# A change to a kernel

A Trainium2 kernel in raw Bass for eight cores. Each change is traced through the code before it is run; then its result is given, and at the end why.

## The inputs

From the reference program:

~~~python
D_MODEL = 1024
BATCH = 8
SEQ = 2048
DEPTH = 1
N_MEM = 256
EPS = 1e-6
MLA_HEADS = 8
MLA_NOPE = 64
MLA_ROPE = 32
MLA_V = 64
MLA_Q_RANK = 384
MLA_KV_RANK = 256
ROPE_THETA = 10000.0
Q_BLOCK = 128
GLA_HEADS = 4
GLA_DK = 64
GLA_DV = 128
GLA_GATE_RANK = 16
GLA_TAU = 16.0
GLA_CHUNK = 64
X_HEADS = 4
X_DH = 128
D_FF = 2816
N_BRANCH = 3
IN_WIDTHS = (MLA_Q_RANK, MLA_KV_RANK, MLA_ROPE,
             GLA_HEADS * GLA_DK, GLA_HEADS * GLA_DK, GLA_HEADS * GLA_DV, GLA_GATE_RANK, GLA_HEADS * GLA_DV,
             X_HEADS * X_DH,
             N_BRANCH * D_MODEL)
D_IN = (MLA_Q_RANK + MLA_KV_RANK + MLA_ROPE + 2 * GLA_HEADS * GLA_DK + 2 * GLA_HEADS * GLA_DV
        + GLA_GATE_RANK + X_HEADS * X_DH + N_BRANCH * D_MODEL)
kernel_name = "hybrid_mla_gla_xattn_macaron"
def setup_inputs(seed: int = 0) -> dict:
    key = jax.random.key(seed)
    ks = iter(jax.random.split(key, 40))
    L, D, F = DEPTH, D_MODEL, D_FF
    def w(shape, fan_in):
        return jax.random.normal(next(ks), shape, jnp.float32) * (fan_in ** -0.5)
    def gain(shape):
        return 1.0 + 0.05 * jax.random.normal(next(ks), shape, jnp.float32)
    def bias(shape, s=0.1):
        return s * jax.random.normal(next(ks), shape, jnp.float32)
    x = jax.random.normal(next(ks), (BATCH, SEQ, D), jnp.float32)
    mem = jax.random.normal(next(ks), (BATCH, N_MEM, D), jnp.float32)
    start = jax.random.randint(next(ks), (BATCH, 1), 0, 4096, dtype=jnp.int32)
    positions = (start + jnp.arange(SEQ, dtype=jnp.int32)[None, :]).astype(jnp.int32)
    return {
        "x": x, "mem": mem, "positions": positions,
        "ffn1_norm": gain((L, D)), "ffn1_wg": w((L, D, F), D), "ffn1_wu": w((L, D, F), D), "ffn1_wd": w((L, F, D), F),
        "mix_norm": gain((L, D)), "mem_norm": gain((L, D)),
        "w_in": w((L, D, D_IN), D), "gate_bias": bias((L, N_BRANCH, D)),
        "mla_q_norm": gain((L, MLA_Q_RANK)),
        "mla_w_uq": w((L, MLA_Q_RANK, MLA_HEADS * (MLA_NOPE + MLA_ROPE)), MLA_Q_RANK),
        "mla_kv_norm": gain((L, MLA_KV_RANK)),
        "mla_w_ukv": w((L, MLA_KV_RANK, MLA_HEADS * (MLA_NOPE + MLA_V)), MLA_KV_RANK),
        "mla_w_o": w((L, MLA_HEADS * MLA_V, D), MLA_HEADS * MLA_V),
        "gla_w_a2": w((L, GLA_GATE_RANK, GLA_HEADS * GLA_DK), GLA_GATE_RANK),
        "gla_b_a": bias((L, GLA_HEADS * GLA_DK)),
        "gla_o_norm": gain((L, GLA_DV)),
        "gla_w_o": w((L, GLA_HEADS * GLA_DV, D), GLA_HEADS * GLA_DV),
        "x_w_kv": w((L, D, 2 * X_HEADS * X_DH), D),
        "x_w_o": w((L, X_HEADS * X_DH, D), X_HEADS * X_DH),
        "w_out": w((L, D, D), D),
        "ffn2_norm": gain((L, D)), "ffn2_wg": w((L, D, F), D), "ffn2_wu": w((L, D, F), D), "ffn2_wd": w((L, F, D), F),
        "final_norm": gain((D,)),
    }
~~~

## The kernel

This version passes the check below. Parts that the changes do not touch are left out, as marked.

~~~python
import math
import numpy as np
import concourse.bass as bass
import concourse.mybir as mybir
from concourse.bass_utils import run_bass_kernel_spmd
F32 = mybir.dt.float32
BF16 = mybir.dt.bfloat16
I32 = mybir.dt.int32
AF = mybir.ActivationFunctionType
ALU = mybir.AluOpType
D = 1024
S = 2048
NMEM = 256
DFF = 2816
EPS = 1e-6
TT = 512
NT = S // TT
ND = DFF // 128
V_F1, V_MIX, V_F2, V_FIN, V_MEM, V_GB, V_QN, V_KVN, V_ON, V_IF, V_PH, V_SG, V_BA = (
    0, 8, 16, 24, 32, 40, 64, 67, 69, 70, 71, 72, 73)
V_SEL = 75
NV = 78
MB = {}
# ... lines 24 to 28 left out
NMB = len(MB)
PARTS = ((0, 4), (4, 3), (7, 4), (11, 4), (15, 3), (18, 4))
WIDE = ((0, 6), (6, 6), (12, 6), (18, 4))
JOINT = {1: (0, 1, 2)}
CLOSING = (0, 1, 2)
FILL_NORMS = (("u", 3), ("z", 0), ("z", 1), ("z", 2))
MZ_END = (3, 0, 1)
NRING = 7
def norm_steps(w, t):
    return [("sq", w, t, c) for c in range(8)] + [("on", w, t)] + [("nm", w, t, c) for c in range(8)]
def down_steps(f, s, t):
    return [("dn", f, s, c, t) for c in range(8)]
def joint(pace, f, side):
    for s in range(1, len(PARTS) - 1):
        base, ns = PARTS[s]
        for j in range(base, base + ns):
            for t in JOINT[f]:
                pace.put(("gu", f, j, t))
                for x in side[:1]:
                    pace.all(x)
                side = side[1:]
        for t in JOINT[f]:
            pace.all(down_steps(f, s, t))
    assert not side
def closing_runs(f, w, order):
    s = len(PARTS) - 1
    base, ns = PARTS[s]
    return ([("gu", f, j, t) for t in order for j in range(base, base + ns)], [x for t in order for x in down_steps(f, s, t)],
            [x for t in order for x in norm_steps(w, t)])
def wide_steps(f, t):
    o = []
    for s, (base, ns) in enumerate(WIDE):
        o += [("gx", f, j, t) for j in range(base, base + ns)]
        if (f, t) != (2, 3) or s < len(WIDE) - 1:
            o += [("dx", f, s, c, t) for c in range(8)]
    return o
def ffn1_steps(pace):
    ns = PARTS[0][1]
    for c in range(8):
        pace.all([("xa", 0, c), ("xo", 0, c)])
    pace.all([("xr", 0)] + [("gw", j, 0) for j in range(3)])
    for c in range(8):
        pace.all([("xa", 1, c), ("xo", 1, c)])
    pace.all([("xr", 1), ("gw", 3, 0)])
    x2 = [[("xa", 2, c), ("xo", 2, c)] for c in range(8)]
    n, d = [[("xn", t, c) for c in range(8)] for t in range(2)], [down_steps(1, 0, t) for t in range(2)]
    for x in [[("gw", 0, 1), ("gw", 1, 1)], *x2[0:4], [("gw", 2, 1)], *x2[4:8], [("xr", 2), ("gw", 3, 1)], n[0][0:4],
              [("nm", "x", 2, c) for c in range(8)], d[0][0:4], [("gu", 1, 0, 2)]]:
        pace.all(x)
    pace.weave([[("gu", 1, j, 2) for j in range(1, ns)]], [n[0][4:8] + d[0][4:8] + n[1] + d[1]])
    pace.all(down_steps(1, 0, 2))
    joint(pace, 1, side_steps())
def side_steps():
    x3 = norm_steps("x", 3)
    rope = [[[("rope", t)], [("rope1", t)], [("rope2", t)]] for t in range(NT)]
    o = [[("const", 0)], [("const", 1)], [], *rope[0], *rope[1]]
    o += [[("mq", i), ("mq", i + 1)] for i in (0, 2)] + [[("mo",)], [], [("mn",)], []]
    o += [[("mk", h), ("mk", h + 1)] for h in (0, 2)] + [[("mv", a, b) for a in range(2) for b in range(2)]]
    o += [x for c in range(8) for x in ([x3[c]], [])[:1 + c % 2]]
    return o + [[x3[8]], x3[9:11], x3[11:13], x3[13:15], x3[15:17]] + rope[2] + rope[3]
def proj_steps(t):
    return ([("kv", t, 3), ("kv", t, 4), ("ls", t, "kv"), ("tl", t), ("kv", t, 0), ("kv", t, 1), ("lo", t, "kv"), ("kv", t, 2),
             ("ls", t, "q")]
            + [("uk", t, j) for j in range(2)] + [("lo", t, "q")] + [("uk", t, j) for j in (2, 3)] + [("uv", t, i) for i in range(4)])
def query_steps(t, heads):
    return [("q", t, h) for h in heads]
def gates_steps(t):
    return ([("gv", t, 0), ("ga", t), ("gv", t, 1), ("gv", t, 2), ("ge", t), ("gv", t, 3)]
            + [("gq", t, p) for p in range(2)] + [("gk", t, p) for p in range(2)] + [("kt", t)])
def chunk_steps(t):
    o = [("cha", t, 0), ("chd", t, 0)]
    for i in range(4):
        o.append(("cho", t, i))
        if i < 3:
            o.append(("cha", t, i + 1))
        o.append(("chn", t, i))
        if i < 3:
            o.append(("chd", t, i + 1))
    return o
def cross_steps(t):
    return [x for i in range(4) for x in (("xq", t, i), ("xs", t, i, 0), ("xs", t, i, 1), ("xv", t, i))]
def merge_steps(t):
    return ([("gr", t, h) for h in range(4)]
            + [("mz", t, cg, b, c2) for cg in range(4) for b in (2, 1, 0) for c2 in range(2)])
def out_steps(t):
    return [("out", t, c) for c in range(8)]
def head_steps(t, h):
    o = []
    for k in range(4 * t):
        o.append(("sc", t, h, k))
        if k >= 2:
            o.append(("pv", t, h, k - 2))
    for g in range(3):
        o.append(("dg", t, h, g))
        if t and g < 2:
            o.append(("pv", t, h, 4 * t - 2 + g))
    return o, [("pv", t, h, 4 * t + d) for d in (0, 1, 3, 2)]
def attention_steps(t):
    o, behind = [], []
    for h in range(8):
        a, b = head_steps(t, h)
        o += a[:2] + behind + a[2:]
        behind = b + [("nrm", t, h)]
    return o + behind
# ... lines 133 to 158 left out
OPS = {"xa": "cS", "xr": "le", "xn": "L", "gu": "sL", "gw": "LsLL", "gx": "tLL", "dn": "L", "dx": "L", "sq": "cL", "on": "le", "nm": "L", "const": "M" * 8,
# ... lines 160 to 163 left out
LENGTH = {"S": 0.25, "M": 0.45, "L": 0.69, "X": 1.3}
TABLES = {"e": {"exp", "ln"}, "l": {"ln"}, "t": {"exp", "silu"}, "s": {"silu"}, "n": {"silu"}}
COLUMN, ACT_OP, TABLE_LOAD = 0.2155, 0.62, 1.3
def root_step(w, t):
    return ("xr", t) if (w, t) == ("x", 2) else ("on", w, t)
# ... lines 169 to 185 left out
def needs(step):
# ... lines 187 to 211 left out
        before = {(1, 3): ("nm", "x", 3, 7), (2, 0): ("nm", "u", 3, 7), (2, 1): ("nm", "z", 0, 7), (2, 2): ("nm", "z", 1, 7)}.get((t, i))
        part = [s for s, (base, _ns) in enumerate(WIDE) if base <= step[2]][-1]
        return [("nm", "x" if t == 1 else "n", i, 7)] + ([before] if before else []) + ([("dx", 2, part - 2, 7, 3)] if (t, i) == (2, 3) and part >= 2 else [])
    if k in ("dn", "dx"):
        base, ns = (PARTS if k == "dn" else WIDE)[step[2]]
        s0 = k == "dn" and t == 1 and step[2] == 0 and i < 2
        return [("gw", 3, i) if s0 else ("gu" if k == "dn" else "gx", t, base + ns - 1, i)] + ({("dx", 1, 3): [("nm", "u", 1, 7)], ("dx", 2, 1): [("nm", "z", 0, 7), ("nm", "n", 1, 7)],
                                                                                                 ("dx", 2, 2): [("nm", "z", 1, 7), ("nm", "n", 2, 7)]}.get((k, t, i), []))
    if k == "ge":
        return [("ga", t), ("lo", t, "q")]
    if k == "kv":
        return [("nm", "u", t, 7)] + ([("out", t - 1, 7), ("nm", "n", t - 1, 3)] if t else []) + ([("gx", 2, ND - 1, 0)] if t == 3 else [])
    if k == "gv" and i == 0:
        return [("lo", t, "q")]
# ... lines 226 to 236 left out
        return [("cha", t, i)] + ([("chd", t, i - 1), ("q", t, 7)] if i else [])
    if k == "chn":
        return [("cho", t, i)] + ([("mz", t - 1, 3, 1, 1)] if t else [("dn", 1, len(PARTS) - 1, 7, 0)])
    if k == "xs":
        return [("xq", t, step[2])]
    if k == "xv":
        return [("xs", t, i, 1)] + ([("mz", t - 1, 3, 2, 1)] if t else [])
    if k == "gr":
        return [("chn", t, 3), ("xv", t, 3), ("nm", "u", t, 7)]
    if k == "mz":
        return [[("nrm", t, 7), ("gr", t, 3)], [("gr", t, 3)], [("xv", t, 3), ("gr", t, 3)]][step[3]]
    if k == "out":
        return [("mz", t, 3, 0, 1)] + ([("dx", 1, len(WIDE) - 1, 7, 3)] if t == 3 else [])
    if k == "sq":
        w, t = step[1:3]
        full, wide = ("dn", len(PARTS) - 1), ("dx", len(WIDE) - 1)
        if w == "n":
            return [("out", t, i)]
        if w == "x":
            return []
        kind, last = wide if (w, t) in FILL_NORMS else full
        return [(kind, 1 if w == "u" else 2, last, i, t)]
    return []
DELAY = {("dx", 1, 0, 0, 3): (("nm", "u", 1, 7), 12.0), ("dx", 2, 0, 0, 1): (("nm", "z", 0, 7), 14.0),
         ("dx", 2, 0, 0, 2): (("nm", "z", 1, 7), 14.0), ("kv", 3, 3): (("gx", 2, ND - 1, 0), 6.0)}
ARRIVAL = {("xa", 0): 8.0, ("gw", 0, 0): 13.0, ("xa", 1): 25.0, ("xa", 2): 40.0}
HELD = {("gx", 1, 18, 3): ("out", 0, 7), ("gx", 2, 18, 0): ("out", 1, 7)}
NEVER = 1e9
USES = {"xw": 2, "cq": 2, "ukv": 8, "uq": 4, "gv": 4, "gq": 2, "gk": 2, "xq": 2, "gr": 2, "gz": 2, "wo": 2, "wout": 2, "gx": 1, "dx": 2}
def uses(b):
    if b[0] == "gu":
        return len(JOINT[1])
    if b[0] == "dn":
        return 4 * len(JOINT[1])
    if b[:4] == ("dx", 2, len(WIDE) - 1, 3):
        return 4
    return USES[b[0]]
class Pace:
    def __init__(self):
        self.order, self.when = [], {}
        self.free = [0.0, 0.0, 0.0]
        self.table = {"ln"}
        self.squares = self.moved = 0.0
        self.turn = 0
        self.ready = {}
        self.bank, self.held = {}, {}
        self.loads, self.left, self.freed = [], {}, {}
    def empty(self, b):
        return self.ready.get(self.held[b][1][0], NEVER) if b in self.held else 0.0
    def choose(self, s):
        t, chosen = 0.0, {}
        for n, (kind, _end) in tiles(s).items():
            own = sorted(self.empty(b) for b in self.held if self.held[b][0] == kind and b not in chosen.values())
            if len(own) >= LIMITS[kind]:
                t = max(t, own[-LIMITS[kind]])
            b = min((b for b in range(8) if b not in chosen.values()), key=lambda b: (self.empty(b), b))
            chosen[n] = b
            t = max(t, self.empty(b))
        return t, chosen
    def transfer(self, b, n, moved):
        if n < NRING:
            return moved, 0.0
        wide = from_f32(b)
        end = max(self.freed.get(self.loads[n - NRING], NEVER) if n - NRING < len(self.loads) else NEVER, moved) + (3.1 if wide else 1.6)
        return end, end + (2.8 if wide else 2.2)
    def begin(self, s):
# ... lines 303 to 322 left out
    def rank(self, s, progress, main, i):
        seed = SEEDS[min(self.turn // SEGMENT, len(SEEDS) - 1)]
        a, b = ((seed * (self.turn * 31 + i * 7 + k) * 2654435761 >> 7) % 1024 / 1024 for k in (1, 2))
        wait = max(self.begin(s) - self.free[0], SLACK)
        return wait + WAIT_SHARE * a, progress + PROGRESS_SHARE * b * (seed > 0) - (LEAD if main else 0.0) - (0.0 if cost(s) else LIGHT), i
    def put(self, s):
        at = self.begin(s)
# ... lines 330 to 336 left out
        for x in operations(s):
            e = 1 if x.islower() else 2
            if x in TABLES:
# ... lines 340 to 342 left out
                self.table = self.table & TABLES[x]
            done = self.free[e] = max(done + 0.06, self.free[e]) + (ACT_OP if e == 1 else LENGTH[x])
        if s[0] == "sq":
            self.squares = done
        self.ready[s] = done + 0.06
        for n, b in self.choose(s)[1].items():
            kind, end = tiles(s)[n]
            self.bank[s, n] = b, self.held.get(b, (None, None))[1]
            self.held[b] = kind, end
        for b in blocks(s):
            if b not in self.left:
# ... lines 354 to 360 left out
    def all(self, steps):
        for s in steps:
            self.put(s)
    def weave(self, *groups, until=None):
        runs = [(g, list(r)) for g, group in enumerate(groups) for r in group if r]
        total = [sum(max(cost(s), 0.1) for r in group for s in r) or 1.0 for group in groups]
        done, at = [0.0] * len(groups), [0] * len(runs)
        while True:
            left = [i for i, (_g, r) in enumerate(runs) if at[i] < len(r)]
            if not left or until is not None and not any(runs[i][0] == until for i in left):
                return [[x for i in left if runs[i][0] == g for x in runs[i][1][at[i]:]] for g in range(len(groups))]
            i = min(left, key=lambda i: self.rank(runs[i][1][at[i]], done[runs[i][0]] / total[runs[i][0]], runs[i][0] == until, i))
            g, r = runs[i]
            self.turn += 1
            self.put(r[at[i]])
            done[g] += max(cost(r[at[i]]), 0.1)
            at[i] += 1
SLACK = 0.1
SEGMENT = 40
SEEDS = (0,)
WAIT_SHARE = 0.6
PROGRESS_SHARE = 0.1
PATIENCE = 5.0
LEAD = 0.2
LIGHT = 1.0
LIMITS = {"f": 8, "w": 4, "n": 2, "s": 3, "o": 2, "g": 2, "m": 8}
def mixer_steps(pace):
    low, gated, cross, att, merge, normed = [], [], [], [], [], []
    for t in range(NT):
        low += proj_steps(t) + query_steps(t, range(8))
        gated += gates_steps(t) + chunk_steps(t)
        cross += cross_steps(t)
        att += attention_steps(t)
        merge += merge_steps(t) + out_steps(t)
        normed += norm_steps("n", t)
    fill = wide_steps(1, 3) + wide_steps(2, 0) + wide_steps(2, 1) + wide_steps(2, 2)
    closed = norm_steps("u", 3) + norm_steps("z", 0) + norm_steps("z", 1) + norm_steps("z", 2)
    g, d, n = closing_runs(1, "u", CLOSING)
    pace.turn = 47
    first = [r[:m] for r, m in ((low, 28), (gated, 11), (cross, 8))]
    _, n, _, own = pace.weave([g], [n], [d], first, until=2)
    gone = set(pace.order)
    low, gated, cross = ([x for x in r if x not in gone] for r in (low, gated, cross))
    pace.weave([n + att], [low, gated, cross], [merge, normed], [fill, closed], until=2)
    gone = set(pace.order)
    return [[x for x in r if x not in gone] for r in (fill, closed)]
def ffn2_steps(pace, rest):
    last = wide_steps(2, 3)
    pace.weave(rest, [[x for x in last if x[0] == "gx"]], [[x for x in last if x[0] == "dx"]])
    o = [("zl",)]
    for h in range(2):
# ... lines 412 to 419 left out
def plan():
    pace = Pace()
    ffn1_steps(pace)
    ffn2_steps(pace, mixer_steps(pace))
    return pace
def by_act(step):
    k, t = step[0], step[1]
    if k == "uk":
        return t == 0 or step[2] % 2 == 0
    if k in ("uv", "gv", "kv"):
        return t < 2 or (k == "gv" and step[2] % 2 == 0)
    return False
# ... lines 432 to 585 left out
def blocks(step):
    k = step[0]
    if k == "gu":
        return [("gu", step[1], step[2])]
    if k == "gw":
        return [("gu", 1, step[1])]
    if k == "dn":
        return [("dn", step[1], step[2], step[3] // 4)]
    if k == "gx":
        return [("gx", *step[1:])]
    if k == "dx":
        return [("dx", step[1], step[2], step[4], step[3] // 2)]
    if k == "dh":
        return [("dx", 2, len(WIDE) - 1, 3, step[2] // 2)]
    if k == "mk":
        return [("xw", step[1] // 2)]
    if k == "mv":
        return [("xw", 2 + step[1])]
    if k == "kv":
        return [("cq", step[1], step[2] // 2)]
    if k == "tl":
        return [("cq", step[1], 2)]
    if k in ("uk", "uv"):
        return [("ukv", step[1], 0)]
    if k == "q":
        return [("uq", step[1], step[2] // 4)]
    if k == "gv":
        return [("gv", step[1], 0), ("gv", step[1], 1)]
    if k in ("gq", "gk"):
        return [(k, step[1], 0)]
    if k == "xq":
        return [("xq", step[1], step[2] // 2)]
    if k == "gr":
        return [("gr", step[1], step[2] // 2)]
    if k == "mz":
        return [("gz", step[1], step[2] * 3 + step[3]), ("wo", step[1], step[2] * 3 + step[3])]
    if k == "out":
        return [("wout", step[1], step[2] // 2)]
    return []
EARLY = ("cq", "ukv", "uq", "gv", "gq", "gk", "gz", "wo")
def from_f32(block):
    k = block[0]
    if k in ("gx", "dx"):
        return block[1] == 2 and block[3] == 0
    return k in ("gu", "dn", "xw") or k not in EARLY and block[1] == 0
def kept(block):
    return from_f32(block) and block[0] != "xw"
def copies_of(block):
    k = block[0]
    if k == "gx":
        return [("gu", 1, block[2]) if block[1] == 1 else ("gx", 2, block[2], 0)]
    if k == "dx":
        return [x for x in LOADS if (x[:2] == ("dn", 1) if block[1] == 1 else x[:2] == ("dx", 2) and x[3] == 0)]
    return [] if k in EARLY else [(k, 0, block[2])]
PLAN = plan()
ORDER = PLAN.order
assert len(set(ORDER)) == len(ORDER)
AT, BEFORE = {}, {}
TOTAL = {"pe": 0, "act": 0, "dve": 0}
for _s in ORDER:
    BEFORE[_s] = dict(TOTAL)
    for _e, _names in finishes(_s).items():
        for _n in _names:
            TOTAL[_e] += 1
            assert (_s, _n) not in AT
            AT[_s, _n] = (_e, TOTAL[_e])
BANK = {_x: _b for _x, (_b, _end) in PLAN.bank.items()}
EMPTY = {_x: AT[_end] if _end else None for _x, (_b, _end) in PLAN.bank.items()}
LOADS, RELEASE = [], {}
for _s in ORDER:
    for _b in blocks(_s):
        if _b not in RELEASE:
            LOADS.append(_b)
        RELEASE[_b] = AT[_s, finishes(_s)["pe"][-1]]
PLACE = {_b: _i for _i, _b in enumerate(LOADS)}
NTH = {}
for _i, _b in enumerate(LOADS):
    NTH[_b] = 1 + sum(from_f32(_x) == from_f32(_b) for _x in LOADS[_i % NRING:_i:NRING])
GU = [_s for _s in ORDER if _s[0] in ("gu", "gw", "gx")]
TURN = {_s: _i for _i, _s in enumerate(GU)}
SCORES = [_s for _s in ORDER if _s[0] in ("sc", "dg")]
SCORE_TURN = {_s: _i for _i, _s in enumerate(SCORES)}
NPT = 6
def values_of(step):
    k, t, h = step[:3]
    return ("pv", t, h, step[3] if k == "sc" else 4 * t + (0, 3, 2)[step[3]])
PART_OF = {j: (s, base, ns) for s, (base, ns) in enumerate(PARTS) for j in range(base, base + ns)}
class Lane:
    def __init__(self, engine):
        self.engine = engine
        self.seen = {}
    def wait_ge(self, sem, count):
        if count > self.seen.get(sem.name, 0):
            self.seen[sem.name] = count
            self.engine.wait_ge(sem, count)
def build_program():
    nc = bass.Bass("TRN2", target_bir_lowering=False, dynamic_dma_scratch_size=4096)
    opened = []
    def enter(cm):
        opened.append(cm)
        return cm.__enter__()
    def din(name, shape, dt=F32):
        return nc.dram_tensor(name, list(shape), dt, kind="ExternalInput").ap()
    def sb(name, shape, dt):
        return enter(nc.sbuf_tensor(name, list(shape), dt))
    def semaphore(name):
        return enter(nc.semaphore(name))
# ... lines 693 to 704 left out
    out_d = nc.dram_tensor("outT", [NT, 128, 8 * TT], F32, kind="ExternalOutput").ap()
    gub_d = {f: nc.dram_tensor(f"gub{f}", [ND, 128, 2048], BF16).ap() for f in (1, 2)}
    dnb_d = {f: nc.dram_tensor(f"dnb{f}", [4, 128, 256 * ND], BF16).ap() for f in (1, 2)}
    wb_d = nc.dram_tensor("wb", [NMB, 128, 2048], BF16).ap()
    sp_d = nc.dram_tensor("spill", [NT, 128, 8 * TT], F32).ap()
    hS = sb("hS", [128, 2, 8, TT], F32)
    B = sb("B", [128, 8, S], BF16)
# ... lines 712 to 717 left out
    X = [sb(f"X{i}", [128, TT], F32) for i in range(9)]
    M = sb("M", [128, 4, TT], F32)
    P = sb("P", [128, 3, TT], F32)
    F = [sb(f"F{i}", [128, TT], F32) for i in range(2)]
# ... lines 722 to 738 left out
    psum = enter(nc.psum_tensor("ps_all", [128, 8, 512], F32))
    done = {"pe": semaphore("pe_done"), "act": semaphore("act_done"), "dve": semaphore("dve_done")}
    PE, ACT, DVE = done["pe"], done["act"], done["dve"]
    setup = semaphore("setup_done")
    x_in = [[semaphore(f"x{t}_in{i}") for i in range(4)] for t in range(NT)]
    vecs_in = semaphore("vecs_in")
    small_in = semaphore("small_in")
    wa2_in = semaphore("wa2_in")
    mem_in = semaphore("mem_in")
    pos_in = [semaphore(f"pos_in{t}") for t in range(NT)]
    slot_in = {q: [semaphore(f"{q}_slot_in{i}") for i in range(NRING)] for q in ("pool", "sp")}
    early_in = {b: semaphore(f"early_in{b}") for b in EARLY_COLUMNS}
    slot_kept = [semaphore(f"slot_kept{i}") for i in range(NRING)]
    spilled = [semaphore(f"spilled{t}") for t in range(NT)]
    xs_in = [semaphore(f"xs_in{i}") for i in range(4)]
    res_in = [semaphore(f"res_in{i}") for i in range(8)]
    res_out = [semaphore(f"res_out{i}") for i in range(8)]
    krope_in = semaphore("krope_in")
    u3_in = semaphore("u3_in")
    h_in = [semaphore(f"h_in{t}") for t in range(NT)]
    stored = semaphore("stored")
    def bf(ap):
        return ap.bitcast(BF16)
    def half(slot, i):
        return bf(slot)[:, i * TT:(i + 1) * TT]
    def h_pair(f, t, c):
        if (f, t) == (1, 2):
            place = va[:].rearrange("p a b c d -> p (a b c d)")[:, 4096 + c * 1024:4096 + (c + 2) * 1024]
            return place.bitcast(F32).rearrange("p (c n) -> p c n", c=2)
        return hS[:, 1 if t == (1 if f == 1 else 3) or (f, t) == (1, 3) else 0, c:c + 2, :]
    def h_at(f, t, c):
        return h_pair(f, t, c // 2 * 2)[:, c % 2, :]
    def xn_at(t, c):
        return B[:, c, t * TT:(t + 1) * TT]
    def u_made(t, c):
        return B[:, c, 3 * TT:4 * TT] if t == 3 else nt[:, t, c, :]
    def u_at(t, c):
        return nt[:, t % 3, c, :]
    def n2_at(t, c):
        return nt[:, t % 3, c, :]
    gT = [X[i][:] for i in (0, 1, 4)]
    accs = [X[i][:] for i in (2, 3)]
    def a_at(f, t, j, part=0):
        if (f, t) == (2, 3):
            return oa[:, 6 * (part % 2) + j, :]
        return oa[:, (4, 8, 0)[t] + j, :] if f == 1 and t < 3 else aF[:, j, :]
    def om_at(t, i):
        return oa[:, i, :]
    def og_at(t, i):
        return oa[:, 4 + i, :]
    def ox_at(t, i):
        return oa[:, 8 + i, :]
    def res_at(t, c):
        if t in (1, 2):
            return M[:, c, :] if c < 4 else X[5][:] if c == 4 else P[:, c - 5, :]
        return h_at(2, t, c)
    def xr_at(t, c):
        return half(M[:, c // 2, :], c % 2) if t == 0 else qh[:, c, :]
    def mT_at(c):
        return qh[:, c, :]
    kr = half(X[6][:], 0)
    def mt_at(c):
        return qh[:, c // 2, (c % 2) * 256:(c % 2 + 1) * 256]
    def kvq_at(t, i):
        return M[:, i - 1, :] if i else qh[:, 0:2, :].rearrange("p a n -> p (a n)").bitcast(F32)
    def ckvn_at(i):
        return half(X[7][:], i)
    def cqn_at(i):
        return half(X[8][:], i) if i < 2 else half(X[5][:], 1)
    def table_rows(t):
        return 64 * (1 - t % 2)
    def table(t, a, b):
        return cs[table_rows(t) + a:table_rows(t) + b, (t // 2) * TT:(t // 2 + 1) * TT]
    def pt_at(step):
        n = SCORE_TURN[step] % NPT
        return half(P[:, n // 2, :], n % 2)
    def key_at(h, kc):
        return B[:, h, kc * 128:(kc + 1) * 128]
    def value_at(kc, h):
        return va[:, kc, h // 2].rearrange("p a d -> p (a d)")[:, (h % 2) * 64:(h % 2) * 64 + 128]
    def vcol(c, lo=0, hi=128):
        return vecs[lo:hi, c:c + 1]
    def k_at(pr):
        return half(M[:, 0, :], pr)
    def kt_at(i):
        return bf(M[:, 1, :])[:, i * 256:(i + 1) * 256]
    def v_at(i):
        return half(M[:, 2 + i // 2, :], i % 2)
    def norm_places(w, t):
        if w == "n":
            return (X[0][:], X[1][:]), X[2][:], X[8][:]
        if (w, t) in FILL_NORMS:
            return (F[0][:], F[1][:]), aF[:, 4:6, :].rearrange("p a n -> p (a n)").bitcast(F32), F[0][:]
        if w == "u":
            return (P[:, 0, :], P[:, 1, :]), P[:, 2, :], P[:, 2, :]
        return (X[6][:], X[7][:]), X[8][:], X[8][:]
    def whole_sum(w, t):
        return half(norm_places(w, t)[0][0], 0)
    def norm_from(w, t, c):
        if (w, t) == ("x", 3):
            return X[c % 4][:]
        return res_at(t, c) if w == "n" else h_at(1 if w in ("x", "u") else 2, t, c)
    def norm_to(w, t, c):
        return {"x": xn_at, "u": u_made, "n": n2_at}[w](t, c) if w != "z" else h_at(2, t, c)
    def silu_at(s):
        return F[TURN[s] % 2][:]
    norm_gain = {"x": V_F1, "u": V_MIX, "n": V_F2, "z": V_FIN}
    def ps(step, name):
        return psum[:, BANK[step, name], :]
    def after(name, step):
        engine, count = AT[step, name]
        return done[engine], count
    def empty(step, name):
        return (done[EMPTY[step, name][0]], EMPTY[step, name][1]) if EMPTY[step, name] else (PE, 0)
    def landed(block):
        return slot_in["pool" if from_f32(block) else "sp"][PLACE[block] % NRING], 16 * NTH[block]
    def weights(block, n, k):
        return ring[PLACE[block] % NRING][:, 0:n].rearrange("p (a b) -> p a b", a=k)
    def normed(f, t, k):
        if f == 2:
            return after("o", ("nm", "n", t, k))
        return after("n", ("xn", t, k)) if t < 2 else after("o", ("nm", "x", t, k))
    def u_there(t, k):
        return after("o", ("nm", "u", t, k)) if t < 3 else (u3_in, 16)
    def down_weights(f, s, c):
        base, ns = PARTS[s]
        w = ring[PLACE["dn", f, s, c // 4] % NRING][:, 0:512 * ns].rearrange("p (q j n) -> p q j n", q=2, j=ns)
        return [w[:, (c // 2) % 2, j, (c % 2) * 128:(c % 2 + 1) * 128] for j in range(ns)]
    def wide_weights(f, part, t, c):
        base, ns = WIDE[part]
        w = ring[PLACE["dx", f, part, t, c // 2] % NRING][:, 0:256 * ns].rearrange("p (j n) -> p j n", j=ns)
        return [w[:, j, c % 2 * 128:(c % 2 + 1) * 128] for j in range(ns)]
    def tensor(pe, e):
        def project(out, w, col, source, nk, last=True):
            i = None
            for k in range(nk):
                i = e.matmul(out, lhsT=w[:, k, col:col + 128], rhs=source(k), start=k == 0, stop=k == nk - 1)
            return i
        for s in ORDER:
# ... lines 878 to 902 left out
            elif k == "dn":
# ... lines 904 to 908 left out
                for j in range(ns):
                    pe.wait_ge(*after("a", ("gw", j, t) if f == 1 and t < 2 and not part else ("gu", f, base + j, t)))
                    i = e.matmul(ps(s, "y"), lhsT=w[j], rhs=a_at(f, t, j), start=j == 0, stop=j == ns - 1)
                i.then_inc(PE, 1)
            elif k == "dx":
# ... lines 914 to 918 left out
                for j in range(ns):
                    pe.wait_ge(*after("a", ("gx", f, base + j, t)))
                    i = e.matmul(ps(s, "y"), lhsT=w[j], rhs=a_at(f, t, j, part), start=j == 0, stop=j == ns - 1)
                i.then_inc(PE, 1)
            elif k == "on":
                pe.wait_ge(*empty(s, "o"))
                pe.wait_ge(*after("s", ("sq", *s[1:], 7)))
                e.matmul(ps(s, "o"), lhsT=ones[:], rhs=whole_sum(*s[1:]), start=True, stop=True).then_inc(PE, 1)
            elif k == "mo":
# ... lines 928 to 933 left out
            elif k == "mk":
                h = s[1]
                w = weights(("xw", h // 2), 2048, 8)
                pe.wait_ge(*landed(("xw", h // 2)))
                pe.wait_ge(*empty(s, "p"))
                pe.wait_ge(*after("n7", ("mn",)))
                project(ps(s, "p")[:, 0:NMEM], w, h % 2 * 128, mt_at, 8).then_inc(PE, 1)
            elif k == "mv":
                a, m = s[1:]
                w = weights(("xw", 2 + a), 2048, 8)
                pe.wait_ge(*landed(("xw", 2 + a)))
                pe.wait_ge(*empty(s, "p"))
                for c in range(8):
# ... lines 947 to 1102 left out
            elif k == "out":
# ... lines 1104 to 1106 left out
                pe.wait_ge(*empty(s, "p"))
                pe.wait_ge(*after("s", ("mz", t, 3, 0, 1)))
                project(ps(s, "p"), weights(block, 2048, 8), c % 2 * 128, mT_at, 8).then_inc(PE, 1)
            elif k == "dh":
# ... lines 1111 to 1116 left out
                for j in range(ns):
                    pe.wait_ge(*after("a", ("gx", 2, base + j, 3)))
                    i = e.matmul(ps(s, "y")[:, h * 256:h * 256 + 256], lhsT=w[j], rhs=a_at(2, 3, j, part)[:, h * 256:h * 256 + 256],
                                 start=j == 0, stop=j == ns - 1)
# ... lines 1121 to 1129 left out
    def scalar(act, e):
        def inverse_root(s, out, source):
            e.activation(out=out, in_=source, func=AF.Ln, bias=eps_c).then_inc(ACT, 1)
            act.wait_ge(*after("l", s))
            e.activation(out=out, in_=out, func=AF.Exp, scale=-0.5).then_inc(ACT, 1)
        def silu_free(s):
            n = TURN[s]
            if n >= 2:
                act.wait_ge(*after("a", GU[n - 2]))
            if s in NORM_BEFORE:
                act.wait_ge(*after("o", ("nm", *NORM_BEFORE[s], 7)))
        act.wait_ge(setup, 1)
        e.activation(out=hv[:, 27:28], in_=eps_c, func=AF.Ln)
        for s in ORDER:
# ... lines 1144 to 1146 left out
            if k == "xa":
                t, c = s[1:]
                act.wait_ge(x_in[t][c // 2], 16)
                if t or c >= 4:
                    act.wait_ge(*after("o", ("xo", t, c - 4) if c >= 4 else ("xo", t - 1, c + 4)))
                e.activation(out=half(P[:, c // 2 % 2, :], c % 2), in_=h_at(1, t, c), func=AF.Square, scale=D ** -0.5).then_inc(ACT, 1)
            elif k == "xr":
                act.wait_ge(*after("o", ("xo", s[1], 7)))
                inverse_root(s, X[(4, 5, 8)[s[1]]][:], ps(("xo", s[1], 0), "n"))
            elif k == "gw":
                act.wait_ge(*after("s", s))
                e.activation(out=silu_at(s), in_=silu_at(s), func=AF.Silu).then_inc(ACT, 1)
            elif k == "gu":
                act.wait_ge(*after("g", s))
                silu_free(s)
                e.activation(out=silu_at(s), in_=ps(s, "g"), func=AF.Silu).then_inc(ACT, 1)
            elif k == "gx":
                act.wait_ge(*after("g", s))
                silu_free(s)
                e.activation(out=silu_at(s), in_=ps(s, "g"), func=AF.Tanh, scale=0.5).then_inc(ACT, 1)
            elif k == "sq":
                w, t, c = s[1:]
                turns = norm_places(w, t)[0]
                source = norm_from(w, t, c)
                if (w, t) == ("x", 3):
                    act.wait_ge(*after("n7", ("mn",)))
                    act.wait_ge(xs_in[c % 4], 16 * (1 + c // 4))
                elif w == "x":
                    act.wait_ge(x_in[t][c // 2], 16)
                else:
                    act.wait_ge(*landed_sum(w, t, c))
                if c >= 2:
                    act.wait_ge(*after("s", ("sq", w, t, max(c - 2, 1))))
                elif (w, t) in SQ_BEFORE:
                    act.wait_ge(*after("o", ("nm", *SQ_BEFORE[w, t], 7)))
                if w == "n":
                    act.wait_ge(*after("s", ("mz", t, *MZ_END)))
                if (w, t) in FILL_NORMS:
                    act.wait_ge(*after("a", GU_BEFORE[w, t]))
                e.activation(out=turns[c % 2], in_=source, func=AF.Square, scale=D ** -0.5).then_inc(ACT, 1)
            elif k == "on":
                act.wait_ge(*after("o", s))
                inverse_root(s, norm_places(*s[1:])[2], ps(s, "o"))
            elif k == "rope2":
                act.wait_ge(*after("a11", ("rope1", s[1])))
                e.activation(out=table(s[1], 0, 64), in_=X[5][table_rows(s[1]):table_rows(s[1]) + 64, :], func=AF.Sin).then_inc(ACT, 1)
            elif k == "mq":
                i = s[1]
                act.wait_ge(mem_in, 64)
                act.wait_ge(*after("o", ("nm", "x", 2, 7)))
                e.activation(out=half(X[6 + i // 2][:], i % 2), in_=M[:, i, :], func=AF.Square, scale=D ** -0.5).then_inc(ACT, 1)
            elif k == "mo":
                act.wait_ge(*after("o", s))
                e.activation(out=X[8][:, 0:256], in_=ps(s, "o")[:, 0:256], func=AF.Ln, bias=eps_c).then_inc(ACT, 1)
                act.wait_ge(*after("l", s))
                e.activation(out=X[8][:, 0:256], in_=X[8][:, 0:256], func=AF.Exp, scale=-0.5).then_inc(ACT, 1)
            elif k == "mk":
                act.wait_ge(*after("p", s))
                e.activation(out=kxT[:, s[1], :], in_=ps(s, "p")[:, 0:NMEM], func=AF.Copy).then_inc(ACT, 1)
# ... lines 1206 to 1362 left out
    def vector(dve, e):
        def copy(out, in_):
            return e.tensor_copy(out=out, in_=in_)
        def tt(out, a, b, op):
            return e.tensor_tensor(out=out, in0=a, in1=b, op=op)
        def stt(out, in0, scalar, in1, op0, op1):
            return e.scalar_tensor_tensor(out=out, in0=in0, scalar=scalar, in1=in1, op0=op0, op1=op1)
        def ts(out, in0, s1, s2, op0, op1=None):
            if op1 is None:
                return e.tensor_scalar(out=out, in0=in0, scalar1=s1, scalar2=None, op0=op0)
            return e.tensor_scalar(out=out, in0=in0, scalar1=s1, scalar2=s2, op0=op0, op1=op1)
        def scaled(out, source, col, root):
            return stt(out, source, vcol(col), root, ALU.mult, ALU.mult)
# ... lines 1376 to 1382 left out
        for s in ORDER:
# ... lines 1384 to 1393 left out
            elif k == "xn":
                t, c = s[1:]
                dve.wait_ge(*after("r", ("xr", t)))
                scaled(xn_at(t, c), h_at(1, t, c), V_F1 + c, X[4 + t][:]).then_inc(DVE, 1)
            elif k == "gw":
                j, t = s[1:]
                th, r = silu_at(s), X[4 + t][:]
                if TURN[s] >= 2:
                    dve.wait_ge(*after("a", GU[TURN[s] - 2]))
                dve.wait_ge(*after("g", s))
                dve.wait_ge(*after("r", ("xr", t)))
                tt(th, ps(s, "g"), r, ALU.mult).then_inc(DVE, 1)
                dve.wait_ge(*after("silu", s))
# ... lines 1407 to 1415 left out
            elif k == "gx":
# ... lines 1417 to 1422 left out
                if (f, t) == (2, 3) and part >= 2:
                    dve.wait_ge(*after("y", ("dx", 2, part - 2, 7, 3)))
                tt(a_at(f, t, j - WIDE[part][0], part), silu_at(s), ps(s, "u"), ALU.mult).then_inc(DVE, 1)
            elif k == "dn":
                f, part, c, t = s[1:]
# ... lines 1428 to 1443 left out
            elif k == "sq":
# ... lines 1445 to 1449 left out
                if c == 1:
                    tt(total, turns[0], turns[1], ALU.add).then_inc(DVE, 1)
                    continue
                dve.wait_ge(*after("s", ("sq", w, t, c - 1)))
                tt(whole_sum(w, t) if c == 7 else total, total, turns[c % 2], ALU.add).then_inc(DVE, 1)
            elif k == "nm":
# ... lines 1456 to 1459 left out
                if w == "n":
                    dve.wait_ge(*after("p", ("mz", t, *MZ_END)))
                scaled(norm_to(w, t, c), norm_from(w, t, c), norm_gain[w] + c, norm_places(w, t)[2]).then_inc(DVE, 1)
            elif k == "const":
                n = 0
                def step(i):
                    nonlocal n
                    i.then_inc(DVE, 1)
                    dve.wait_ge(*after(f"c{n}", s))
                    n += 1
# ... lines 1470 to 1479 left out
                dve.wait_ge(wa2_in, 16)
                dve.wait_ge(*after("a", ("gw", 3, 1)))
                for i in range(3):
                    step(copy(part, w32))
# ... lines 1484 to 1492 left out
                def step(i):
                    nonlocal n
                    i.then_inc(DVE, 1)
                    dve.wait_ge(*after(f"a{n}", s))
                    n += 1
# ... lines 1498 to 1586 left out
            elif k == "nrm":
# ... lines 1588 to 1590 left out
                if t:
                    dve.wait_ge(*after("p", ("mz", t - 1, *MZ_END)))
                else:
                    dve.wait_ge(*after("y", ("dn", 1, len(PARTS) - 1, 7, 2)))
# ... lines 1595 to 1639 left out
            elif k == "chn":
                t, i = s[1:]
                dve.wait_ge(*after("r", s))
                if t:
                    dve.wait_ge(*after("p", ("mz", t - 1, 3, 1, 1)))
                else:
                    dve.wait_ge(*after("y", ("dn", 1, len(PARTS) - 1, 7, 0)))
# ... lines 1647 to 1652 left out
            elif k == "xv":
# ... lines 1654 to 1656 left out
                if t:
                    dve.wait_ge(*after("p", ("mz", t - 1, 3, 2, 1)))
                else:
                    dve.wait_ge(*after("y", ("dn", 1, len(PARTS) - 1, 7, 1)))
# ... lines 1661 to 1669 left out
            elif k == "mz":
# ... lines 1671 to 1675 left out
                if b == 2:
                    if cg:
                        dve.wait_ge(*after("s", ("mz", t, cg - 1, 0, c2)))
                    stt(acc, g, 1.0, ps(s, "p"), ALU.add, ALU.mult).then_inc(DVE, 1)
                else:
# ... lines 1681 to 1685 left out
            elif k == "out":
# ... lines 1687 to 1692 left out
                else:
                    dve.wait_ge(*after("h", ("dx", 1, len(WIDE) - 1, c, 3)))
                stt(res_at(t, c), ps(s, "p"), 0.5, res_at(t, c), ALU.mult, ALU.add).then_inc(DVE, 1)
            elif k == "dh":
                h, c = s[1:]
                dst = h_at(2, 3, c)[:, h * 256:h * 256 + 256]
                dve.wait_ge(*after("y", s))
                dve.wait_ge(*after("h", ("dx", 2, len(WIDE) - 2, c, 3)))
                stt(dst, ps(s, "y")[:, h * 256:h * 256 + 256], 0.25, dst, ALU.mult, ALU.add).then_inc(DVE, 1)
            elif k == "zs":
# ... lines 1703 to 1725 left out
    def ring_load(lane, e, block):
        out, wide, copy = places_of(block)
        n = PLACE[block]
        if n >= NRING:
            engine, count = RELEASE[LOADS[n - NRING]]
            lane.wait_ge(done[engine], count)
            if LOADS[n - NRING] in KEPT:
                lane.wait_ge(slot_kept[n % NRING], 16 * KEPT[LOADS[n - NRING]])
        e.dma_start(out=out, in_=wide if from_f32(block) else copy).then_inc(slot_in["pool" if from_f32(block) else "sp"][n % NRING], 16)
    early = [MB[x[0], x[2]][0] for x in LOADS if x[0] in EARLY and x[1] == 0]
    def sync(sp, e):
        def x_load(t, i):
            e.dma_start(out=h_pair(1, t, 2 * i),
                        in_=x_d[t][:, 2 * i * TT:(2 * i + 2) * TT].rearrange("p (c n) -> p c n", c=2)).then_inc(x_in[t][i], 16)
        def x3_load(n):
            c = n % 8
            e.dma_start(out=X[n % 4][:], in_=x_d[3][:, c * TT:(c + 1) * TT]).then_inc(xs_in[n % 4], 16)
        for i in range(4):
            x_load(0, i)
        e.dma_start(out=vecs[:], in_=vecs_d).then_inc(vecs_in, 16)
        sp.wait_ge(*landed(LOADS[0]))
        for i in range(4):
            x_load(1, i)
        sp.wait_ge(*landed(LOADS[2]))
        for i in range(4):
            x_load(2, i)
        for s in ORDER:
# ... lines 1753 to 1763 left out
            if s == ("xn", 1, 7):
                sp.wait_ge(*after("n", ("xn", 0, 7)))
                sp.wait_ge(*after("a", ("gw", 3, 1)))
                e.dma_start(out=X[4][:, 0:256], in_=wa2_d).then_inc(wa2_in, 16)
            if s == ("const", 0):
# ... lines 1769 to 1800 left out
    def gpsimd(pool, e):
        pool.wait_ge(x_in[0][1], 16)
        first = [b for b in LOADS if b[0] == "xw" or b[:2] in (("gu", 1), ("dn", 1))]
        for n, block in enumerate(first):
# ... lines 1805 to 1815 left out
        def krope(t):
            pool.wait_ge(*after("kr", ("tl", t)))
            pool.wait_ge(*after("p", ("tl", t)))
            if t == 3:
                pool.wait_ge(u3_in, 16)
            for r in range(2):
                e.dma_start(out=B[64 + 32 * r:96 + 32 * r, :, t * TT:(t + 1) * TT],
                            in_=kr[64:96, :].unsqueeze(1).broadcast_to([32, 8, TT])).then_inc(krope_in, 16)
        def res_load(t, c):
            pool.wait_ge(spilled[t], 64)
            e.dma_start(out=res_at(t, c), in_=sp_d[t][:, c * TT:(c + 1) * TT]).then_inc(res_in[c], 16)
        for s in ORDER:
# ... lines 1828 to 1853 left out
            if s[:2] == ("sq", "n") and s[2] in (1, 2):
                t, c = s[2:]
                pool.wait_ge(*after("h", ("out", t, c)))
                e.dma_start(out=sp_d[t][:, c * TT:(c + 1) * TT], in_=res_at(t, c)).then_inc(res_out[c], 16)
            if s == later(("gx", 2, ND - 1, 0), ("nm", "u", 3, 7)):
                pool.wait_ge(*after("u", ("gx", 2, ND - 1, 0)))
                pool.wait_ge(*after("o", ("nm", "u", 3, 7)))
                e.dma_start(out=nt[:, 0], in_=B[:, :, 3 * TT:4 * TT]).then_inc(u3_in, 16)
            for t in (1, 2):
                if s == later(("nm", "z", t - 1, 7), ("sq", "n", t, 7)):
                    pool.wait_ge(stored, 64 * t)
                    for c in range(8):
# ... lines 1866 to 1869 left out
    def kvq_free(t, i):
        return (after("p", ("cho", t - 1, 3)) if i else after("p", ("out", t - 1, 7))) if t else (PE, 0)
    def squares_free(t):
        return after("o", ("on", "n", t - 1)) if t else after("o", ("nm", "x", 3, 7))
    def landed_sum(w, t, c):
        if w == "n":
            return after("h", ("out", t, c))
        f = 1 if w == "u" else 2
        return after("h", ("dx", f, len(WIDE) - 1, c, t) if (w, t) in FILL_NORMS else ("dn", f, len(PARTS) - 1, c, t))
    def gates_free(t):
        return after("kr", ("tl", t))
    tensor(Lane(nc.tensor), nc.tensor)
    scalar(Lane(nc.scalar), nc.scalar)
    vector(Lane(nc.vector), nc.vector)
    sync(Lane(nc.sync), nc.sync)
    gpsimd(Lane(nc.gpsimd), nc.gpsimd)
    for cm in reversed(opened):
        cm.__exit__(None, None, None)
    return nc
TWO_PI = 2.0 * math.pi
C1 = 6.28125
C2 = TWO_PI - C1
MZ = {t: [s for s in ORDER if s[0] == "mz" and s[1] == t] for t in range(NT)}
AT_POSITION = {s: i for i, s in enumerate(ORDER)}
GU_BEFORE = {x: max((g for g in GU if AT_POSITION[g] < AT_POSITION["sq", *x, 0]), key=AT_POSITION.get) for x in FILL_NORMS}
NORM_BEFORE = {}
for _g in GU:
    _n = [x for x in FILL_NORMS if AT_POSITION["nm", *x, 7] < AT_POSITION[_g]]
    if _n:
        NORM_BEFORE[_g] = max(_n, key=lambda x: AT_POSITION["nm", *x, 7])
SQ_BEFORE = {("u", a): ("u", b) for a, b in zip(CLOSING[1:], CLOSING)}
STORE_AHEAD = 0
X3_AT = ORDER[AT_POSITION["nm", "u", 1, 7] + 8]
PART_OF_WIDE = {j: s for s, (base, ns) in enumerate(WIDE) for j in range(base, base + ns)}
def later(a, b):
    return max(a, b, key=AT_POSITION.get)
LOAD_AFTER = {}
_last = {}
for _s in ORDER:
    for _b in blocks(_s):
        _last[_b] = _s
for _i, _b in enumerate(LOADS):
    if _i >= NRING:
        LOAD_AFTER.setdefault(_last[LOADS[_i - NRING]], []).append(_b)
EARLY_COLUMNS = {b: c for (k, _i), (b, c) in MB.items() if k in EARLY}
KEPT, STORE_AT = {}, {}
_first = {}
for _i, _s in enumerate(ORDER):
    for _b in blocks(_s):
        _first.setdefault(_b, _i)
for _i, _b in enumerate(LOADS):
    if kept(_b):
        KEPT[_b] = 1 + sum(PLACE[_x] % NRING == _i % NRING for _x in KEPT)
        _at = _first[_b] - STORE_AHEAD
        if _i >= NRING:
            _at = max(_at, AT_POSITION[_last[LOADS[_i - NRING]]])
        STORE_AT.setdefault(ORDER[max(_at, 0)], []).append(_b)
def copies_in(block):
    o = {}
    for x in copies_of(block):
        slot = PLACE[x] % NRING
        o[slot] = max(o.get(slot, 0), KEPT[x])
    return sorted(o.items())
def _prep_shared(inp):
# ... lines 1934 to 1937 left out
    def put(col, v):
        v = np.asarray(v, f32).reshape(-1)
        n = v.size // 128
        vecs[:, col:col + n] = v.reshape(n, 128).T
# ... lines 1942 to 1953 left out
    vecs[:, V_IF] = np.tile(inv_freq, 8)
# ... lines 1955 to 1963 left out
    def tiled(w):
        k, n = w.shape[0] // 128, w.shape[1]
        return w.reshape(k, 128, n).transpose(1, 0, 2).reshape(128, k * n)
    def ffn_w(a, b, c):
        wg, wu, wd = g(a)[0], g(b)[0], g(c)[0]
        gu = np.empty((ND, 128, 2048), f32)
        for i in range(ND):
            sl = slice(i * 128, (i + 1) * 128)
            gu[i, :, 0:1024], gu[i, :, 1024:2048] = tiled(wg[:, sl]), tiled(wu[:, sl])
        dn = np.stack([tiled(wd[:, q * 256:(q + 1) * 256]) for q in range(4)])
        return gu, dn
    wm = np.zeros((NMB, 128, 2048), f32)
    def block(name, i, w):
        b, n = MB[(name, i)]
        wm[b][:, 0:n] = tiled(w)
# ... lines 1979 to 1981 left out
    tail[:, 0:64] = np.tile(w_in[:, o[6]:o[7]], (1, 4))
# ... lines 1983 to 2007 left out
    xw = np.stack([tiled(g("x_w_kv")[0][:, i * 256:(i + 1) * 256]) for i in range(4)])
# ... lines 2009 to 2012 left out
    return {
        "vecs": vecs, "utri": (jj <= tq).astype(f32), "ident": (jj == tq).astype(f32),
        "smask": smask, "wa2": np.ascontiguousarray(np.tile(g("gla_w_a2")[0], (8, 1))),
# ... lines 2016 to 2018 left out
_CACHE = {}
# ... lines 2020 to 2038 left out
~~~

## The check

Each version is built for the chip and then run in the instruction-level simulator with its race detector on. The run must end, and the outputs must be finite and agree with the reference within bounds. A version can fail by a data race, a semaphore race, a deadlock, NaN or inf, wrong values, a read of memory that it has not written, or a refusal by the build. The simulator fills memory that was never written with NaN and refuses most reads of bytes that still belong to an earlier tile. The race detector takes semaphore waits and drains, with what follows from them, as order. Queue order serves between TensorE's matmuls and transposes, except in the row-tile case below; on another engine it does not order a compute instruction's write after an earlier compute instruction's read, whatever the distance. It also counts as data races, when nothing orders them, two engines on one PSUM bank and 32-partition quadrant, reads included; two matmuls from different row tiles of one tiling mode into one bank and quadrant; and two Pool instructions in which different Q7 cores both read or both write the same 16 partitions, the cores being counted from each operand's start partition. A wait on an engine's compute instruction covers its earlier compute instructions. Most reads of SBUF or PSUM bytes last written under another tensor's name are refused, padding included.

## Change 1, to the kernel above

~~~diff
--- before.py
+++ after.py
@@ -84,8 +84,7 @@
     o = [[("const", 0)], [("const", 1)], [], *rope[0], *rope[1]]
     o += [[("mq", i), ("mq", i + 1)] for i in (0, 2)] + [[("mo",)], [], [("mn",)], []]
     o += [[("mk", h), ("mk", h + 1)] for h in (0, 2)] + [[("mv", a, b) for a in range(2) for b in range(2)]]
-    o += [x for c in range(8) for x in ([x3[c]], [])[:1 + c % 2]]
-    return o + [[x3[8]], x3[9:11], x3[11:13], x3[13:15], x3[15:17]] + rope[2] + rope[3]
+    return o + [[x] for x in x3[0:8]] + rope[2] + [[x] for x in x3[8:13]] + rope[3] + [[x] for x in x3[13:17]]
 def proj_steps(t):
     return ([("kv", t, 3), ("kv", t, 4), ("ls", t, "kv"), ("tl", t), ("kv", t, 0), ("kv", t, 1), ("lo", t, "kv"), ("kv", t, 2),
              ("ls", t, "q")]
@@ -260,7 +259,7 @@
 DELAY = {("dx", 1, 0, 0, 3): (("nm", "u", 1, 7), 12.0), ("dx", 2, 0, 0, 1): (("nm", "z", 0, 7), 14.0),
          ("dx", 2, 0, 0, 2): (("nm", "z", 1, 7), 14.0), ("kv", 3, 3): (("gx", 2, ND - 1, 0), 6.0)}
 ARRIVAL = {("xa", 0): 8.0, ("gw", 0, 0): 13.0, ("xa", 1): 25.0, ("xa", 2): 40.0}
-HELD = {("gx", 1, 18, 3): ("out", 0, 7), ("gx", 2, 18, 0): ("out", 1, 7)}
+HELD = {("gx", 2, 18, 2): ("out", 3, 3)}
 NEVER = 1e9
 USES = {"xw": 2, "cq": 2, "ukv": 8, "uq": 4, "gv": 4, "gq": 2, "gk": 2, "xq": 2, "gr": 2, "gz": 2, "wo": 2, "wout": 2, "gx": 1, "dx": 2}
 def uses(b):
@@ -381,7 +380,7 @@
 WAIT_SHARE = 0.6
 PROGRESS_SHARE = 0.1
 PATIENCE = 5.0
-LEAD = 0.2
+LEAD = -0.2
 LIGHT = 1.0
 LIMITS = {"f": 8, "w": 4, "n": 2, "s": 3, "o": 2, "g": 2, "m": 8}
 def mixer_steps(pace):
@@ -626,16 +625,16 @@
 def from_f32(block):
     k = block[0]
     if k in ("gx", "dx"):
-        return block[1] == 2 and block[3] == 0
+        return block[1] == 2 and block[3] == 0 or block[:3] == ("dx", 2, len(WIDE) - 1)
     return k in ("gu", "dn", "xw") or k not in EARLY and block[1] == 0
 def kept(block):
-    return from_f32(block) and block[0] != "xw"
+    return from_f32(block) and block[0] != "xw" and block[:3] != ("dx", 2, len(WIDE) - 1)
 def copies_of(block):
     k = block[0]
     if k == "gx":
         return [("gu", 1, block[2]) if block[1] == 1 else ("gx", 2, block[2], 0)]
     if k == "dx":
-        return [x for x in LOADS if (x[:2] == ("dn", 1) if block[1] == 1 else x[:2] == ("dx", 2) and x[3] == 0)]
+        return [x for x in LOADS if (x[:2] == ("dn", 1) if block[1] == 1 else x[:2] == ("dx", 2) and x[3] == 0 and kept(x))]
     return [] if k in EARLY else [(k, 0, block[2])]
 PLAN = plan()
 ORDER = PLAN.order
~~~

### Trace

1. The hunks, in diff order.
- `side_steps`: the four-at-a-time x3 list and the trailing `rope[2] + rope[3]` become squares one by one, `rope[2]`, `x3[8:13]`, `rope[3]`, `x3[13:17]`. Among what it touches are X[0..3], X[5], X[6..8], `cs` and `xs_in`, and only in order.
- `HELD`: two planner holds go and `("gx", 2, 18, 2)` is held for `("out", 3, 3)`.
- `LEAD`: 0.2 becomes -0.2, in `rank` only.
- `from_f32`, `kept`, `copies_of`: the blocks `("dx", 2, 3, t, q)` come from float32 for every t, are not kept, and leave the copy list.

2. Does the side list still fit `joint`? Parts 1 to 4 have 3+4+4+3 = 14 values of j, times three t, so 42 places; `assert not side` demands at most 42 entries. Before: 3 for const and the blank, 6 rope, 2 mq, 4 for mo, blank, mn, blank, 2 mk, 1 mv = 18; then 12 + 5 + 6 = 41. After: 18 + 8 + 3 + 5 + 3 + 4 = 41. `norm_steps("x", 3)` has 17 entries: squares 0..7, `on` at 8, `nm` at 9..16. The slices 0:8, 8:13 and 13:17 cover each once. The assertion holds and no step is lost or duplicated.

3. Does `rope[2]` between the last square and `on` destroy live x3 data? After square 7 the live bytes in the norm's scratch are `whole_sum`, the first half of X[6], waiting for the ones matmul; later X[8] holds the root for `nm`. The printed rope line is `e.activation(out=table(s[1], 0, 64), in_=X[5][table_rows(s[1]):...], func=AF.Sin)`: it reads X[5] and writes `cs`. X[5] is not one of `norm_places("x", 3)`, which are X[6], X[7], X[8], nor a source, which is X[c % 4]. For t=2 the rows are 64..127 and for t=3 they are 0..63, so the two angle tiles are also disjoint. The vector scratch of `rope` and `rope1` and the position load sit in left-out lines, so nothing is concluded about them. On the printed lines no x3 byte is overwritten.

4. Do the streamed x3 sources keep their order? The square waits `xs_in[c % 4], 16 * (1 + c // 4)`: c=0 waits 16, c=3 waits 16 on its own semaphore, c=7 waits 32. All sixteen x3 steps keep their order among themselves, so load counts per semaphore stay monotone. The triggers are left out in `sync`. The DVE turn waits for squares are `after("s", ("sq", w, t, max(c - 2, 1)))`, independent of neighbours. Rope steps between them alter counts in `AT`, which are recomputed from `ORDER`.

5. Does something that relied on the rope steps being last now start early? Later users of X[6..8] wait through `squares_free(0)`, which is `after("o", ("nm", "x", 3, 7))`. That step is now after the DVE parts of `rope[3]`, so a wait on it covers more, not less. The ACT sine is `rope2`, which waits `after("a11", ("rope1", s[1]))`; this edge remains. The reuse of X[5] as `cqn_at(2)` lies in left-out lines.

6. Can the new hold block planning? `("gx", 2, 18, 2)` waits for `("out", 3, 3)`. That needs `("mz", 3, 3, 0, 1)` and `("dx", 1, 3, 7, 3)`, and `kv` of t=3 needs `("gx", 2, 21, 0)`. In `fill`, those f=1 and f=2,t=0 steps precede the t=2 ones. No printed need of `out` 3 reaches a step after `("gx", 2, 18, 2)`. The planner always takes a minimum over what remains, so a held run does not end `weave`. How `begin` treats `HELD` is left out.

7. Does dropping the two old holds expose aF? `a_at(1, 3, j)` is `aF[:, j, :]`, and FILL_NORMS use aF[:, 4:6]. Last wide part is (18, 4), so j-base is 0..3, clear of 4:6. Before the next tile, `needs` for gx returns `before`, for instance (2,0) after `("nm", "u", 3, 7)`; and `dx` for (2,1) has `("nm", "z", 0, 7)`. These are structural and survive.

8. The silu buffers F serve both gx steps and FILL_NORMS. Could the new order put a gx of (2,3) inside norm z of t=2? The `before` dictionary has no (2,3) entry, and the hold pushes t=2's last part toward the end, next to the (2,3) steps. `silu_free` waits `GU[n - 2]` and, after a finished norm, `NORM_BEFORE`; a gx between square 0 and `nm` 7 would have neither. Whether `begin` or the left-out tail of `needs` forbids that position is not printed. This stays as an open risk, of the race kind, not a demonstrated fault.

9. Hunk four: which queue and semaphore serve the new blocks? `landed` uses `slot_in["pool" if from_f32(block) else "sp"][PLACE[block] % NRING]` with `16 * NTH[block]`, and `ring_load` increments the same expression. NTH counts blocks of the same kind in the same slot (`LOADS[_i % NRING:_i:NRING]`), so for slot i the k-th pool load waits 16k. A next load in the slot first waits `RELEASE[LOADS[n - NRING]]`, so two loads never share a semaphore in flight. The Trainium skill's DMA page says a cast during DMA needs SWDGE, issued from GpSimd; the float32 to BF16 load is on the pool side whenever the issue follows `from_f32`. The issuing loops are left out.

10. Who writes and reads the DRAM copies? Part 3 of f=2 is no longer written to `dnb_d[2]`, as `kept` excludes it. Its readers are t=0..2 of `("dx", 2, 3, ...)` and `dh`, whose block is `("dx", 2, 3, 3, c // 2)`. All of these now satisfy `from_f32` and take `wide`. Parts 0 to 2 for t=1..3 still read copies written from t=0 blocks, which remain kept. `copies_of` filters with `kept(x)`, so `KEPT[x]` in `copies_in` meets no missing key. `slot_kept` waits only arise for members of `KEPT`, with counts recomputed over the reduced set.

11. Can the pool queue deadlock with the extra loads? Loads are hung on `_last[LOADS[_i - NRING]]` in `ORDER`, before the consuming step. The pool's printed waits, such as `pool.wait_ge(stored, 64 * t)` placed at `later(("nm", "z", t - 1, 7), ("sq", "n", t, 7))`, also look at steps already passed. Every printed wait points backward in `ORDER`, so no cycle appears.

12. Do PSUM banks or LEAD matter? `BANK` and `EMPTY` are rebuilt from the plan, and the first matmul into each PSUM tile waits `empty(s, ...)`. LEAD changes only the choice among ready runs.

13. Weighing: counts, semaphores and copy bookkeeping close on printed lines. The riskiest new access is the interleaving of F between gx of (2,3) and norm z of t=2, with the rope scratch second; neither is shown to fail. The part 3 weight reads close on `landed`. The forecast is a pass, with a data race as the likeliest alternative.

Verdict before the run: it passes the check (chance of passing: 64 in 100).

### Result

The version failed with a data race.

~~~text
RaceCondition: Single-core race (core 0)
WRITE(F0) without proper synchronization with prior op READ(F0) which is DVE instruction #1506, but this WRITE is only synchronized with DVE instructions through #1505.
Prior Instruction I-16699 : DVE TensorTensor out=[dt.float32@aF_set+1024:[[1536, 128], [1, 512]]] in=[dt.float32@aF_set+1024:[[1536, 128], [1, 512]], dt.float32@F0_set:[[512, 128], [1, 512]]] op=AluOpType.add  update:S[dve_done]++1
Current Instruction I-12663 : ACT Activation out=[dt.float32@F0_set:[[512, 128], [1, 512]]] in=[dt.float32@ps_all_set+2048:[[4096, 128], [1, 512]], 0, 0.5, 0] func=ActivationFunctionType.Tanh  update:S[act_done]++1
~~~

## Trying a fix

Step 8 found it. READ #1506 is an even square's add, total += turns[0], into aF[:, 4:6]; the unsynchronised WRITE is a gx Tanh into F0, likely a (2,3) step inside norm z 2. `before` must order ("nm", "z", 2, 7) first.

~~~diff
--- before.py
+++ after.py
@@ -209,5 +209,6 @@
         return [("nm", "x", i, 7) if i >= 2 else ("xn", i, 7)]
     if k == "gx":
-        before = {(1, 3): ("nm", "x", 3, 7), (2, 0): ("nm", "u", 3, 7), (2, 1): ("nm", "z", 0, 7), (2, 2): ("nm", "z", 1, 7)}.get((t, i))
+        before = {(1, 3): ("nm", "x", 3, 7), (2, 0): ("nm", "u", 3, 7), (2, 1): ("nm", "z", 0, 7), (2, 2): ("nm", "z", 1, 7),
+                  (2, 3): ("nm", "z", 2, 7)}.get((t, i))
         part = [s for s, (base, _ns) in enumerate(WIDE) if base <= step[2]][-1]
         return [("nm", "x" if t == 1 else "n", i, 7)] + ([before] if before else []) + ([("dx", 2, part - 2, 7, 3)] if (t, i) == (2, 3) and part >= 2 else [])
~~~

Every gx of (2,3) now follows ("nm", "z", 2, 7) in `ORDER`, so NORM_BEFORE gives `silu_free` the wait that covers the adds. No cycle arises: norm z 2 needs only the closing dx steps of t=2. Counts are rebuilt from the new plan. The remaining risk is that the reordered tail or the moved rope steps expose a fault in left-out lines; a pass is more likely. Chance of passing: 80 in 100.

The patched version passed the check.

The pass bears out that z2 and the `gx` steps of (2,3) were the pair, although the message names no tile and the new entry also puts those steps after every earlier closing norm. The entry cures it: the plan puts ("nm", "z", 2, 7) first, and `silu_free` then waits for it. It puts those steps' matmuls behind norm z2's `on` matmul in the TensorE queue, so they cannot overlap its squares, and keeps the whole change. No other tile lacks an entry. The patched version was not run on a chip.

## Why change 1 failed

The deciding rule is the check's: a write must be ordered after an earlier read on another engine, by waits and what follows from them. The printed waits are sure to cover this pair only where the plan keeps the `gx` outside the norm: `GU_BEFORE` for a `gx` before its square 0, `NORM_BEFORE` for one after its `nm` 7. No entry in `needs` kept it there; before the change, likely only the planned order did. A chip is at risk too: the Trainium skill's architecture page calls unsynchronised access by independent engines a real hazard, and F[0] also holds the norm's root. The failing version was not run on a chip.

The trace in hindsight. Step 8 named the exact pair, then left it as "an open risk, of the race kind, not a demonstrated fault", saying that the tail of `needs` was not printed. The `gx` return of `needs` is printed, and step 8 itself read that `before` has no (2,3) key. Step 6 noted that the planner takes a minimum over what remains, so it does not promise that a norm runs unbroken.

Step 8 also named the pull of the new hold but did not follow it into `ffn2_steps`, which weaves the leftover `closed` with the `gx` of (2,3). Its "would have neither" is loose: a `gx` in the middle still waits for `GU[n - 2]`, but that wait need not reach the running norm's adds, and by the message it did not. Step 13 then weighed the pair as not shown to fail.

Step 13's other risk, the rope scratch, is not named by the message, and the patched version passes with the rope steps where the change put them. Step 11's claim that every printed wait points backward was asserted without a walk through them. The recounts of 41 and 42 in step 2 hold. Two small slips do not bear on the fault: step 1 calls the old x3 list four-at-a-time, but it took squares singly and `nm` steps in pairs, and step 4 counts sixteen x3 steps where step 2 rightly has 17.

To carry over. When a change moves planner holds or priorities, check for each scratch buffer shared by two runs that every interleaving is either forbidden by the planner's needs or covered by waits, including the middle of the other run, and not only its start and end.
